# Transformer block: pooling, gated recurrence, memory cross-attention, output and convolutional feed-forward

A Trainium2 kernel in Tile, and a series of changes to it. Each change is traced through the code, then its result is given.

The kernel runs one layer on 1024 prompt tokens and 64 sample tokens with features on the 128 partitions, and splits fp32 operands into high and low F32R parts for the large projections. Generators such as `hgrn`, `xattn` and `pool_mix` are woven between projection matmuls by `weave`, so TensorE, VectorE and ScalarE work on different parts at once. In `hgrn` each head builds its scores level by level: matmuls fill a PSUM `bank` tile, and `copy_predicated` or `act` moves the selected part into `scT` and `scS`, which later matmuls multiply with the values. SBUF tiles come from `const` and from tagged slots in `rowp` and per-stage pools; in stage `in` the four `psB` banks serve all `bank` tiles. Semaphores are generated from the recorded reads and writes of each tile, and `enter` closes one stage's pools before the next opens.

## The inputs

The reference program's inputs, by name, type and shape:

~~~text
x_prompt: float32 [1, 1024, 1024]
x_sample: float32 [8, 8, 1024]
mem_prompt: float32 [1, 256, 1024]
state_pool: float32 [1, 8, 15, 256]
state_hgrn: float32 [1, 8, 4, 128, 128]
state_conv: float32 [1, 8, 2, 2816]
cache_mem_k: float32 [1, 8, 256, 4, 64]
cache_mem_v: float32 [1, 8, 256, 4, 64]
ln1_g: float32 [1, 1024]
w_in: float32 [1, 1024, 2560]
pool_w: float32 [1, 4, 64, 64]
pool_scale: float32 [1, 256]
hgrn_lb_logits: float32 [2, 512]
hgrn_onorm_g: float32 [1, 512]
mem_norm_g: float32 [1, 1024]
w_mem_kv: float32 [1, 1024, 512]
w_out: float32 [1, 1024, 1024]
ln2_g: float32 [1, 1024]
w_up: float32 [1, 1024, 5632]
conv_w: float32 [1, 3, 2816]
conv_b: float32 [1, 2816]
w_down: float32 [1, 2816, 1024]
lnf_g: float32 [1024]
~~~

## The kernel

This version passes the check below. Parts that the changes do not touch are left out, as marked.

~~~python
from contextlib import ExitStack
import numpy as np
import concourse.bass as bass
import concourse.bacc as bacc
import concourse.tile as tile
from concourse import mybir
from concourse.bass_utils import run_bass_kernel_spmd
F32 = mybir.dt.float32
F32R = mybir.dt.float32r
I32 = mybir.dt.int32
U8 = mybir.dt.uint8
AF = mybir.ActivationFunctionType
ALU = mybir.AluOpType
AX = mybir.AxisListType
PSUM = bass.MemoryType.PSUM
D = 1024
NP = 1024
NS = 64
NT = NP + NS
KT = 8
FF = 2816
FT = FF // 128
EPS = 1e-6
RB = 34
HB = 9
MAGIC = 1597463007.0
CH = [(0, 364), (364, 726), (726, 1088)]
NQ = NT // 4
LEVELS = (1, 2, 4, 8, 16, 32, 64)
NG = FT // 2
KH = FT // 2
HELD = 3
AHEAD = 3
V_LN1, V_LN2, V_LNF, V_MEM = 0, 8, 16, 24
V_PS, V_ON, V_LB0, V_LB1 = 32, 34, 38, 42
V_CW, V_CB = 46, 46 + 3 * FT
NV = V_CB + FT
C_ID, C_ONE, C_CNT, C_BLK = 0, 128, 256, 286
NC = 294
def trunk(ctx, tc, I, O):
    nc = tc.nc
    const = ctx.enter_context(tc.tile_pool(name="const", bufs=1))
    rowp = ctx.enter_context(tc.tile_pool(name="rowp", bufs=1))
    now = {}
    stage = [None]
    def enter(name, tmps, cols, banks):
        if stage[0] is not None:
            stage[0].close()
        stage[0] = ExitStack()
        now["wk"] = stage[0].enter_context(tc.tile_pool(name=f"wk_{name}", bufs=1, reuse_waits="tile"))
        now["psA"] = stage[0].enter_context(
            tc.tile_pool(name=f"psA_{name}", bufs=banks, space=PSUM, reuse_waits="tile"))
        if banks < 8:
            now["psB"] = stage[0].enter_context(
                tc.tile_pool(name=f"psB_{name}", bufs=8 - banks, space=PSUM, reuse_waits="tile"))
        now["tmps"], now["cols"], now["name"] = tmps, cols, name
    enter("in", 7, 416, 4)
    mm = nc.tensor.matmul
    act = nc.scalar.activation
    tt = nc.vector.tensor_tensor
    ts = nc.vector.tensor_scalar
    stt = nc.vector.scalar_tensor_tensor
    def row(name, cols=1106, p=128):
        return rowp.tile([p, cols], F32, tag="row", name=name, bufs=RB)
    def hrow(name, cols=512, p=128, dt=F32):
        return now["wk"].tile([p, cols], dt, tag="half", name=name, bufs=HB)
    def tmp(name, cols=None, dt=F32):
        return now["wk"].tile([128, cols or now["cols"]], dt, tag="tmp", name=name, bufs=now["tmps"])
    def tiny(name, cols, p=128):
        return now["wk"].tile([p, cols], F32, tag="tiny", name=name, bufs=12)
    def work(name, tag, bufs, cols, dt=F32):
        return now["wk"].tile([128, cols], dt, tag=tag, name=name, bufs=bufs)
    def bank(name, shape):
        if now["name"] == "down":
            return acc(name, shape)
        return now["psB"].tile(shape, F32, tag="b", name=name)
    def acc(name, shape):
        return now["psA"].tile(shape, F32, tag="a", name=name)
    xr = [row(f"x{k}", NT) for k in range(KT)]
    vec = const.tile([128, NV], F32, name="vec")
    raw0 = [hrow(f"raw0_{i}") for i in range(2)]
    warm = tiny("warm", 1)
    nc.vector.memset(warm, 0.0)
    act(out=warm, in_=warm, func=AF.Exp)
    def load_x(k, c):
        a, b = CH[c]
        nc.sync.dma_start(out=xr[k][:, a:b], in_=I["xT"][:, k, a:b])
    whi0 = rowp.tile([128, 1024], F32R, tag="row", name="whi0", bufs=RB)
    wlo0 = rowp.tile([128, 1024], F32R, tag="row", name="wlo0", bufs=RB)
    nc.scalar.dma_start(out=vec, in_=I["vec"])
    lb = const.tile([128, 4], F32, name="lb")
    hon = const.tile([128, 4], F32, name="hon")
    om = const.tile([128, 4], F32, name="om")
    def lower_bound():
# ... lines 95 to 103 left out
        tt(out=lmx, in0=e0, in1=e1, op=ALU.add)
        nc.vector.reciprocal(out=lmx, in_=lmx)
        tt(out=lb, in0=e0, in1=lmx, op=ALU.mult)
        tt(out=om, in0=e1, in1=lmx, op=ALU.mult)
    def col(v, i):
        return vec[:, v + i:v + i + 1]
    for k in range(KT):
        load_x(k, 0)
        if k == 4:
            lower_bound()
        if k % 2 == 0:
            q = slice(k * 128, k * 128 + 256)
            r = raw0[k // 4][:, k % 4 * 128:k % 4 * 128 + 256]
            nc.sync.dma_start(out=r, in_=I["win"][6][:, q])
            act(out=whi0[:, q], in_=r, func=AF.Copy)
            tt(out=wlo0[:, q], in0=r, in1=whi0[:, q].bitcast(F32), op=ALU.subtract)
    cst = const.tile([128, NC], F32, name="cst")
    msk = const.tile([128, 5 * 64 + 128], U8, name="msk")
    poolw = const.tile([128, 2, 128], F32, name="poolw")
    chist = const.tile([128, FT, 8, 2], F32, name="chist")
    def load_consts():
        nc.sync.dma_start(out=cst, in_=I["cst"])
        yield
        mskf = hrow("mskf", 5 * 64 + 128)
        nc.sync.dma_start(out=mskf, in_=I["msk"])
        nc.gpsimd.tensor_copy(out=msk, in_=mskf)
        yield
    nc.scalar.dma_start(out=poolw, in_=I["poolw"])
    nc.scalar.dma_start(out=chist, in_=I["chist"])
    ident = cst[:, C_ID:C_ID + 128]
    ones = cst[:, C_ONE:C_ONE + 128]
    def col(v, i):
        return vec[:, v + i:v + i + 1]
    stream = []
    def want(src):
        stream.append(src)
        return len(stream) - 1
    split = []
    class Cols:
        def __init__(self, pieces, w):
            self.pieces, self.w = pieces, w
        def __getitem__(self, key):
            i, o = divmod(key[1].start, self.w)
            return self.pieces[i][:, o:o + key[1].stop - key[1].start]
    raws = {}
    def fetch(n):
        if n not in raws:
            raws[n] = work(f"raw{n}", "raw", 2, 1024)
            e = 256 if n < 4 else 1024
            for q in range(0, 1024, e):
                nc.sync.dma_start(out=raws[n][:, q:q + e], in_=stream[n][:, q:q + e])
    def prep(n):
        fetch(n)
        raw = raws.pop(n)
        if n == 1:
            his = [hrow(f"whi{n}_{i}", dt=F32R) for i in range(2)]
            los = [hrow(f"wlo{n}_{i}", dt=F32R) for i in range(2)]
        else:
            his = [work(f"whi{n}", "hi", 2, 1024, F32R)]
            los = [work(f"wlo{n}", "lo", 2, 1024, F32R)]
        w = 1024 // len(his)
        for i, (hi, lo) in enumerate(zip(his, los)):
            p = slice(i * w, i * w + w)
            act(out=hi, in_=raw[:, p], func=AF.Copy)
            tt(out=lo, in0=raw[:, p], in1=hi.bitcast(F32), op=ALU.subtract)
        split.append((Cols(his, w), Cols(los, w)))
    split.append((Cols([whi0], 1024), Cols([wlo0], 1024)))
    def weights(i, ahead=1):
        while len(split) <= min(i + ahead, len(stream) - 1):
            with tc.high_priority():
                prep(len(split))
        return split[i]
    W = {}
    COLS = {"u": 0, "q": 2, "f": 6, "i": 10, "g": 14, "x": 18}
    FIRST = [("f", 0), ("q", 0), ("i", 0), ("f", 1)]
    WIN = [
# ... lines 180 to 186 left out
    def want_in(lst):
        for nm, j in lst:
            W[nm, j] = want(I["win"][COLS[nm] + j])
# ... lines 190 to 194 left out
    def newton(y, v, a, small):
        if small:
            tt(out=a, in0=y, in1=y, op=ALU.mult)
        else:
            act(out=a, in_=y, func=AF.Square)
        stt(out=a, in0=a, scalar=-0.5, in1=v, op0=ALU.mult, op1=ALU.mult)
        stt(out=y, in0=a, scalar=1.5, in1=y, op0=ALU.add, op1=ALU.mult)
    def rsqrt(ss, dim, y, v, a, small=False):
        ts(out=v, in0=ss, scalar1=1.0 / dim, scalar2=EPS, op0=ALU.mult, op1=ALU.add)
        yi = y.bitcast(I32)
        ts(out=yi, in0=v.bitcast(I32), scalar1=1, scalar2=None, op0=ALU.logical_shift_right)
        ts(out=yi, in0=yi, scalar1=-1.0, scalar2=MAGIC, op0=ALU.mult, op1=ALU.add)
        for _ in range(3):
            newton(y, v, a, small)
    class Op:
        def __init__(self, name):
            self.h = self.l = None
            self.name = name
        def get(self, c):
            if self.h is None:
                self.h = rowp.tile([128, NT], F32R, tag="row", name=f"{self.name}h", bufs=RB)
                self.l = rowp.tile([128, NT], F32R, tag="row", name=f"{self.name}l", bufs=RB)
            a, b = CH[c]
            return self.h[:, a:b], self.l[:, a:b]
# ... lines 219 to 227 left out
    def split_scaled(rows, c, g, ops):
        a, b = CH[c]
        for k in range(KT):
            h, l = ops[k].get(c)
            act(out=h, in_=rows[k][:, a:b], func=AF.Copy, scale=col(g, k))
            stt(out=l, in0=rows[k][:, a:b], scalar=col(g, k), in1=h.bitcast(F32), op0=ALU.mult, op1=ALU.subtract)
    class RowStat:
        def __init__(self, name, n):
            self.name, self.n, self.k = name, n, 0
            self.s = tmp(f"{name}s")
# ... lines 238 to 287 left out
    def rstd_chunk(name, rows, c):
        a, b = CH[c]
        st = RowStat(f"{name}{c}", b - a)
        for k in range(KT):
            st.add(rows[k][:, a:b])
        return st.rstd()
    H = [Op(f"h{k}") for k in range(KT)]
# ... lines 295 to 316 left out
    def drain(*gens):
        for g in gens:
            for _ in g:
                pass
    FR, KR, QR, VR = {}, {}, {}, {}
    def head_evac(nm, h):
# ... lines 323 to 329 left out
        def q_(ps, a, b, c):
            Q = QR[h]
            tt(out=Q[:, a:b], in0=ps, in1=R1[:, a:b], op=ALU.mult)
            s = tmp(f"qs{h}{c}")
            act(out=s[:, 0:b - a], in_=Q[:, a:b], func=AF.Sigmoid)
            tt(out=Q[:, a:b], in0=Q[:, a:b], in1=s[:, 0:b - a], op=ALU.mult)
        def i_(ps, a, b, c):
            tt(out=VR[h][:, a:b], in0=ps, in1=R1[:, a:b], op=ALU.mult)
        return {"f": f_, "q": q_, "i": i_}[nm]
    def head_rows(h):
        if h not in FR:
            FR[h], KR[h] = row(f"f{h}", NT), row(f"K{h}", NT)
        QR[h], VR[h] = row(f"Q{h}", NT), row(f"V{h}", NT)
# ... lines 343 to 355 left out
    def memkv():
# ... lines 357 to 360 left out
        for i in range(2):
            mh.append(rowp.tile([128, 1024], F32R, tag="row", name=f"mh{i}", bufs=RB))
            ml.append(rowp.tile([128, 1024], F32R, tag="row", name=f"ml{i}", bufs=RB))
# ... lines 364 to 407 left out
    def pool_rows():
        up = [row(f"up{j}", 1039) for j in range(2)]
        small = rowp.tile([128, 1104], F32, tag="row", name="small", bufs=RB)
# ... lines 411 to 416 left out
    def evac_u(j):
        def f_(ps, a, b, c):
            e = min(b, NP)
            tt(out=up[j][:, 15 + a:15 + e], in0=ps[:, 0:e - a], in1=R1[:, a:e], op=ALU.mult)
            if b > NP:
                tt(out=us[j][:, :, 15:23], in0=ps[:, e - a:b - a].rearrange("p (b l) -> p b l", b=8),
                   in1=R1[:, e:b].rearrange("p (b l) -> p b l", b=8), op=ALU.mult)
        return f_
    def pool_mix():
# ... lines 426 to 431 left out
        for j in range(2):
# ... lines 433 to 449 left out
            for half in range(2):
                P = slice(64 * half, 64 * half + 64)
                lev = nlev - 2 + half
                s, sx = bufs[lev % 2], sb[lev % 2]
                w = float(2 << lev)
                cnt = cst[P, C_CNT + 15 * j:C_CNT + 15 * j + 15]
                tt(out=s[P, 15:30], in0=s[P, 15:30], in1=cnt, op=ALU.mult)
                stt(out=r[P, 0:NP], in0=s[P, 15:1039], scalar=1.0 / w, in1=up[j][P, 15:1039], op0=ALU.mult, op1=ALU.subtract)
                stt(out=r[P, NP:NT].rearrange("p (b l) -> p b l", b=8), in0=sx[P, :, 15:23], scalar=1.0 / w,
                    in1=us[j][P, :, 15:23], op0=ALU.mult, op1=ALU.subtract)
            yield
            for c in range(3):
                a, b = CH[c]
                ps = bank(f"pp{j}{c}", [128, b - a])
                mm(ps, poolw[:, j, :], r[:, a:b], start=True, stop=True)
                act(out=cat[j][:, a:b], in_=ps, func=AF.Copy, scale=col(V_PS, j))
            yield
    def softmax(name, ps, p):
        mx, sm = tiny(f"{name}mx", 2), tiny(f"{name}sm", 2)
        nc.vector.tensor_reduce(out=mx, in_=ps, axis=AX.X, op=ALU.max)
        ts(out=mx, in0=mx, scalar1=-0.125, scalar2=None, op0=ALU.mult)
        for j in range(2):
            act(out=p[:, j, :], in_=ps[:, j, :], func=AF.Exp, bias=mx[:, j:j + 1], scale=0.125, accum_out=sm[:, j:j + 1])
        nc.vector.reciprocal(out=sm, in_=sm)
        for j in range(2):
            ts(out=p[:, j, :], in0=p[:, j, :], scalar1=sm[:, j:j + 1], scalar2=None, op0=ALU.mult)
    def qx_evac(j):
        def f_(ps, a, b, c):
            tt(out=qx[j][:, a:b], in0=ps, in1=R1[:, a:b], op=ALU.mult)
        return f_
    def xattn():
        qs = hrow("qs").rearrange("p (f b c) -> p f b c", f=2, b=8)
        nc.gpsimd.memset(qs, 0.0)
        for ft in range(2):
            cat[6 + ft] = row(f"cat{6 + ft}", NT)
            for half in range(2):
                P = slice(64 * half, 64 * half + 64)
                h = 2 * ft + half
                nc.gpsimd.tensor_copy(out=qs[P, ft, :, h * 8:h * 8 + 8],
                                      in_=qx[ft][P, NP:NT].rearrange("p (b l) -> p b l", b=8))
        ssc = bank("ssc", [128, 2, 256])
        svt = []
        for b in range(8):
            kt_ = hrow(f"skt{b}").rearrange("p (f m) -> p f m", f=2)
            nc.sync.dma_start(out=kt_, in_=I["skT"][b])
            o = 32 * (b % 4)
            for ft in range(2):
                mm(ssc[o:o + 32, b // 4, :], qs[:, ft, b, :], kt_[:, ft, :], start=ft == 0, stop=ft == 1,
                   tile_position=(0, o))
            if b % 2:
                yield
        spr = hrow("spr").rearrange("p (g m) -> p g m", g=2)
        softmax("xs", ssc, spr)
        yield
        stp = bank("stp", [128, 4, 128])
        for i in range(4):
            nc.tensor.transpose(stp[:, i, :], spr[:, i // 2, (i % 2) * 128:(i % 2) * 128 + 128], ident)
        spT = hrow("spT").rearrange("p (g t c) -> p g t c", g=2, t=2)
        act(out=spT, in_=stp.rearrange("p (g t) c -> p g t c", g=2), func=AF.Copy)
        yield
        so = bank("so", [128, 2, 8, 16])
        for b in range(8):
            v_ = hrow(f"svt{b}").rearrange("p (t f) -> p t f", t=2)
            nc.sync.dma_start(out=v_, in_=I["sv"][b])
            for ft in range(2):
                for t in range(2):
                    o = 32 * (b % 4) + 16 * ft
                    mm(so[:, ft, b, :], v_[:, t, ft * 128:ft * 128 + 128], spT[:, b // 4, t, o:o + 16],
                       start=t == 0, stop=t == 1)
            yield
        for ft in range(2):
            for half in range(2):
                P = slice(64 * half, 64 * half + 64)
                act(out=cat[6 + ft][P, NP:NT].rearrange("p (b l) -> p b l", b=8),
                    in_=so[P, ft, :, half * 8:half * 8 + 8], func=AF.Copy)
        yield
        probs = {}
        def scores(n):
            pr = [hrow(f"xp{n}{hf}").rearrange("p (f m) -> p f m", f=2) for hf in range(2)]
            scs = [bank(f"xs{n}{hf}", [128, 2, 256]) for hf in range(2)]
            for ft in range(2):
                for hf in range(2):
                    P = slice(64 * hf, 64 * hf + 64)
                    mm(scs[hf][:, ft, :], qx[ft][P, n * 128:n * 128 + 128], mkT[P, ft, :], start=True, stop=True)
            for hf in range(2):
                softmax(f"x{n}{hf}", scs[hf], pr[hf])
            probs[n] = pr
        scores(0)
        for n in range(8):
# ... lines 539 to 541 left out
            pr = probs.pop(n)
            ps = bank(f"xo{n}", [128, 2, 128])
            pT = [hrow(f"xt{n}{hf}").rearrange("p (f t l) -> p f t l", f=2, t=2) for hf in range(2)]
            for hf in range(2):
                tp = bank(f"xtp{n}{hf}", [128, 4, 128])
                for i in range(4):
                    nc.tensor.transpose(tp[:, i, :], pr[hf][:, i // 2, (i % 2) * 128:(i % 2) * 128 + 128], ident)
                act(out=pT[hf], in_=tp.rearrange("p (f t) l -> p f t l", f=2), func=AF.Copy)
            for ft in range(2):
                for t in range(2):
                    for hf in range(2):
                        h = 2 * ft + hf
                        mm(ps[64 * hf:64 * hf + 64, ft, :], mvt[:, t, h * 64:h * 64 + 64], pT[hf][:, ft, t, :],
                           start=t == 0, stop=t == 1)
            for ft in range(2):
                act(out=cat[6 + ft][:, n * 128:n * 128 + 128], in_=ps[:, ft, :], func=AF.Copy)
            yield
    scT = row("scT", 1024).rearrange("p (n t) -> p n t", n=8)
    nc.gpsimd.memset(scT, 0.0)
    scS = const.tile([64, 64], F32, name="scS")
    nc.gpsimd.memset(scS, 0.0)
    sout = hrow("sout").rearrange("p (h v) -> p h v", h=4)
    TO = {2: 0, 4: 544, 8: 816, 16: 952, 32: 1016, 64: 1048, 128: 1064}
    MD = 5 * 64
    def hgrn(h):
        f, K, Q, V = FR[h], KR[h], QR[h], VR[h]
        dm = msk[:, MD:MD + 128]
        for half in range(2):
            ps = bank(f"dg{h}{half}", [128, 4, 128])
            for i in range(4):
                n = 4 * half + i
                mm(ps[:, i, :], K[:, n * 128:n * 128 + 128], Q[:, n * 128:n * 128 + 128], start=True, stop=True)
            nc.vector.copy_predicated(out=scT[:, 4 * half:4 * half + 4, :],
                                      mask=dm.unsqueeze(1).to_broadcast([128, 4, 128]), data=ps)
        ps = bank(f"dgs{h}", [64, 64])
        mm(ps, K[:, NP:NT], Q[:, NP:NT], start=True, stop=True)
        nc.vector.copy_predicated(out=scS, mask=msk[0:64, MD:MD + 64], data=ps)
        tt(out=Q[:, 0:NT], in0=Q[:, 0:NT], in1=f[:, 0:NT], op=ALU.mult)
        yield
        Vt = row(f"Vt{h}", 1024).rearrange("p (n v) -> p n v", n=8)
        for half in range(2):
            tp = bank(f"vtp{h}{half}", [128, 4, 128])
            for i in range(4):
                n = 4 * half + i
                nc.tensor.transpose(tp[:, i, :], V[:, n * 128:n * 128 + 128], ident)
            act(out=Vt[:, 4 * half:4 * half + 4, :], in_=tp, func=AF.Copy)
        tps = bank(f"vtps{h}", [64, 128])
        nc.tensor.transpose(tps, V[:, NP:NT], ident)
        Vsm = tmp(f"Vsm{h}", 128)
        act(out=Vsm[0:64, :], in_=tps, func=AF.Copy)
        yield
        T = row(f"T{h}", 1072)
        for li, b in enumerate(LEVELS):
            w = NT if b <= 4 else NP
            nb = w // (2 * b)
            Qo = Q[:, 0:NP].rearrange("p (n j two r) -> p n j two r", n=8, two=2, r=b)[:, :, :, 1, :]
            o4 = scT.rearrange("p n (j two r) -> p n j two r", two=2, r=b)[:, :, :, 1, :]
            if b <= 16:
                ps = bank(f"sc{h}_{b}", [128, 8, 64 // b, b])
                for n in range(8):
                    mm(ps[:, n, :, :], K[:, n * 128:n * 128 + 128], Qo[:, n], start=True, stop=True)
                m4 = msk[:, li * 64:li * 64 + 64].rearrange("p (j r) -> p j r", r=b).unsqueeze(1)
                nc.vector.copy_predicated(out=o4, mask=m4.to_broadcast([128, 8, 64 // b, b]), data=ps)
            else:
                nj = 64 // b
                ps = bank(f"sc{h}_{b}", [128, 8, b])
                for n in range(8):
                    for j in range(nj):
                        s0 = 2 * j * b
                        mm(ps[s0:s0 + b, n, :], K[:, n * 128 + s0:n * 128 + s0 + b], Qo[:, n, j, :],
                           start=True, stop=True)
                for j in range(nj):
                    s0 = 2 * j * b
                    act(out=scT[s0:s0 + b, :, s0 + b:s0 + 2 * b], in_=ps[s0:s0 + b], func=AF.Copy)
            if b <= 4:
                pss = bank(f"scs{h}_{b}", [64, 32 // b, b])
                q = Q[:, NP:NT].rearrange("p (j two r) -> p j two r", two=2, r=b)[:, :, 1, :]
                mm(pss, K[:, NP:NT], q, start=True, stop=True)
                o = scS.rearrange("p (j two r) -> p j two r", two=2, r=b)[:, :, 1, :]
                nc.vector.copy_predicated(out=o, mask=msk[0:64, li * 64:li * 64 + 32].rearrange("p (j r) -> p j r", r=b), data=pss)
            Tb = f[:, 0:w] if b == 1 else T[:, TO[b]:TO[b] + w // b]
            Tb = Tb.rearrange("p (j two) -> p j two", two=2)
            Qv = Q[:, 0:w].rearrange("p (j two r) -> p j two r", two=2, r=b)[:, :, 1, :]
            Kv = K[:, 0:w].rearrange("p (j two r) -> p j two r", two=2, r=b)[:, :, 0, :]
            tt(out=Kv, in0=Kv, in1=Tb[:, :, 1].unsqueeze(2).to_broadcast([128, nb, b]), op=ALU.mult)
            tt(out=Qv, in0=Qv, in1=Tb[:, :, 0].unsqueeze(2).to_broadcast([128, nb, b]), op=ALU.mult)
            tt(out=T[:, TO[2 * b]:TO[2 * b] + nb], in0=Tb[:, :, 0], in1=Tb[:, :, 1], op=ALU.mult)
            yield
        S = [None] * 8
        for hf in range(2):
            Kt = hrow(f"Kt{h}{hf}").rearrange("p (n v) -> p n v", n=4)
            tp = bank(f"ktp{h}{hf}", [128, 4, 128])
            for i in range(4):
                n = 4 * hf + i
                nc.tensor.transpose(tp[:, i, :], K[:, n * 128:n * 128 + 128], ident)
            act(out=Kt, in_=tp, func=AF.Copy)
            yield
            us_ = bank(f"U{h}{hf}", [128, 4, 128])
            for i in range(4):
                mm(us_[:, i, :], Kt[:, i, :], Vt[:, 4 * hf + i, :], start=True, stop=True)
            Sh = hrow(f"S{h}{hf}").rearrange("p (n v) -> p n v", n=4)
            for i in range(4):
                n = 4 * hf + i
# ... lines 645 to 647 left out
                if n == 0:
                    nc.vector.tensor_copy(out=dst, in_=us_[:, 0, :])
                else:
                    stt(out=dst, in0=S[n], scalar=T[:, TO[128] + n:TO[128] + n + 1], in1=us_[:, i, :],
                        op0=ALU.mult, op1=ALU.add)
            yield
        tps = bank(f"ktps{h}", [64, 128])
        nc.tensor.transpose(tps, K[:, NP:NT], ident)
        Ks = tmp(f"Ks{h}", 128)
        act(out=Ks[0:64, :], in_=tps, func=AF.Copy)
        o = row(f"o{h}", NT)
        s0 = [hrow(f"s0_{h}{hf}").rearrange("p (b v) -> p b v", b=4) for hf in range(2)]
        for hf in range(2):
            nc.sync.dma_start(out=s0[hf], in_=I["shgrn"][h, hf])
        for hf in range(2):
            ps = bank(f"o{h}{hf}", [128, 4, 128])
            for i in range(4):
                n = 4 * hf + i
                mm(ps[:, i, :], Vt[:, n, :], scT[:, n, :], start=True, stop=n == 0)
                if n > 0:
                    mm(ps[:, i, :], S[n], Q[:, n * 128:n * 128 + 128], start=False, stop=True)
            act(out=o[:, 512 * hf:512 * hf + 512], in_=ps, func=AF.Copy)
            yield
        ps = bank(f"os{h}", [128, 8, 8])
        mm(ps, Vsm[0:64, :], scS, start=True, stop=False, skip_group_check=True)
        for b in range(8):
            mm(ps[:, b, :], s0[b // 4][:, b % 4, :], Q[:, NP + 8 * b:NP + 8 * b + 8], start=False, stop=True,
               skip_group_check=True)
        act(out=o[:, NP:NT], in_=ps, func=AF.Copy)
        yield
        for c in range(3):
            a, b = CH[c]
            n = b - a
            sq = tmp(f"osq{h}{c}")
            act(out=sq[:, 0:n], in_=o[:, a:b], func=AF.Square)
            ss = bank(f"oss{h}{c}", [128, n])
            mm(ss, ones, sq[:, 0:n], start=True, stop=True)
            y, v, t = tmp(f"oy{h}{c}"), tmp(f"ov{h}{c}"), tmp(f"ot{h}{c}")
            rsqrt(ss, 128, y[:, 0:n], v[:, 0:n], t[:, 0:n])
            tt(out=o[:, a:b], in0=o[:, a:b], in1=y[:, 0:n], op=ALU.mult)
            yield
        for hf in range(2):
            Vs = hrow(f"Vs{h}{hf}", 512, 64).rearrange("p (b v) -> p b v", b=4)
            bm = cst[0:64, C_BLK + 4 * hf:C_BLK + 4 * hf + 4].unsqueeze(2).to_broadcast([64, 4, 128])
            tt(out=Vs, in0=Vsm[0:64, :].unsqueeze(1).to_broadcast([64, 4, 128]), in1=bm, op=ALU.mult)
            T8 = T[:, TO[8] + 128 + 4 * hf:TO[8] + 132 + 4 * hf]
            tt(out=s0[hf], in0=s0[hf], in1=T8.unsqueeze(2).to_broadcast([128, 4, 128]), op=ALU.mult)
            us_ = bank(f"Us{h}{hf}", [128, 4, 128])
            mm(us_, Ks[0:64, :], Vs, start=True, stop=True)
            tt(out=s0[hf], in0=s0[hf], in1=us_, op=ALU.add)
            nc.gpsimd.dma_start(out=O["sstate"][h, hf], in_=s0[hf])
        cat[2 + h] = o
        yield
# ... lines 701 to 710 left out
    def weave(units, *fillers, finish=1.0):
        done = [0] * len(fillers)
        for i, u in enumerate(units):
            for t, _ in enumerate(u()):
                part = min(1.0, (4 * i + t + 1) / (finish * 4 * len(units)))
                more = True
                while more:
                    more = False
                    for j, (g, n) in enumerate(fillers):
                        if done[j] < int(part * n + 1e-6):
                            next(g, None)
                            done[j] += 1
                            more = True
    EV = {"f": lambda j: head_evac("f", j), "q": lambda j: head_evac("q", j), "i": lambda j: head_evac("i", j),
          "x": qx_evac, "u": evac_u, "g": g_evac}
    def units(lst, chunk_major=False):
        if chunk_major:
            o = [(nm, j, c) for c in range(3) for nm, j in lst]
        else:
            o = [(nm, j, c) for nm, j in lst for c in range(3)]
        return [lambda nm=nm, j=j, c=c: project(nm, j, c, EV[nm](j)) for nm, j, c in o]
    hg = [hgrn(h) for h in range(4)]
    HS, XS, PS = 20, 31, 9
# ... lines 734 to 742 left out
    qx = [row(f"qx{j}", NT) for j in range(2)]
    weave(units(WIN[2]), (hg[2], HS))
    drain(hg[2])
    xa, pm = xattn(), pool_mix()
    weave(units(WIN[3]), (hg[3], HS), (xa, 16))
    drain(hg[3])
    nc.gpsimd.dma_start(out=O["pstate"], in_=sout)
    up, us, sbs = pool_rows()
    weave(units(WIN[4]), (xa, 10))
    weave(units(WIN[5], True), (pm, PS), (xa, 5), finish=0.7)
    drain(pm, xa)
    enter("ou", 8, NQ, 6)
    order = [2, 3, 4, 5, 6, 7, 0, 1]
    x1d = tc.dram_tile([128, 8, NT], F32, name="x1d")
    fd = tc.dram_tile([128, FT, NT], F32, name="fd")
    def quarter(q, j):
        return (2 * q + j) * NQ, (2 * q + j + 1) * NQ
    xb, CO = {}, {}
    def out_rows(q):
        for kh in range(2):
            for j in range(2):
                t = rowp.tile([128, 4, NQ], F32, tag="row", name=f"xb{q}{kh}{j}", bufs=RB)
                a, b = quarter(q, j)
                nc.sync.dma_start(out=t, in_=I["xT"][:, 4 * kh:4 * kh + 4, a:b])
                xb[q, kh, j] = t
        for k in order:
            t = rowp.tile([128, 2, 2, NQ], F32R, tag="row", name=f"c{k}{q}", bufs=RB)
# ... lines 770 to 773 left out
    def halves(src, name):
        wh = work(f"{name}h", "hi", 3, 512, F32R)
        wl = work(f"{name}l", "lo", 3, 512, F32R)
        act(out=wh, in_=src, func=AF.Copy)
        tt(out=wl, in0=src, in1=wh.bitcast(F32), op=ALU.subtract)
        return wh, wl
    outs = [(q, m, p) for q in range(2) for m in range(8) for p in range(2)]
    oraw, osplit = {}, []
    def out_weights(n):
        while len(osplit) < min(n, len(outs)):
            q, m, p = outs[len(osplit)]
            for m_ in (m, m + 1):
                if (q, m_) not in oraw and m_ < 8:
                    oraw[q, m_] = work(f"or{q}{m_}", "raw", 4, 1024)
                    nc.sync.dma_start(out=oraw[q, m_], in_=I["wout"][m_])
            osplit.append(halves(oraw[q, m][:, 512 * p:512 * p + 512], f"ow{q}{m}{p}"))
    def out_pair(q, sums, fill=iter(())):
        sums.append(row(f"n2s{q}", 4 * NQ).rearrange("p (j i n) -> p j i n", j=2, i=2))
        for m in range(8):
            ps = [acc(f"po{q}{m}{j}", [128, NQ]) for j in range(2)]
            for p in range(2):
                out_weights(16 * q + 2 * m + p + 3)
                wh, wl = osplit[16 * q + 2 * m + p]
                for j in range(2):
                    for i in range(4):
                        w = slice(i * 128, i * 128 + 128)
                        h, l = CO[order[4 * p + i], q][:, 0, j], CO[order[4 * p + i], q][:, 1, j]
                        mm(ps[j], wh[:, w], h, start=p == 0 and i == 0, stop=False)
# ... lines 802 to 810 left out
            if m % 2:
                if m > 1:
                    tt(out=sums[0], in0=sums[0], in1=sq, op=ALU.add)
                for j in range(2):
                    a, b = quarter(q, j)
                    x = xb[q, m // 4, j][:, m % 4 - 1:m % 4 + 1]
                    nc.sync.dma_start(out=x1d[:, m - 1:m + 1, a:b], in_=x)
                    for i in range(2):
                        act(out=x[:, i], in_=x[:, i], func=AF.Copy, scale=col(V_LN2, m - 1 + i))
            next(fill, None)
    XO = {}
    RN = NT - 2 * NQ + 16
    ra = []
    def rms(q, sums):
        offs = (0, 128, NQ - 128)
        ss = bank(f"n2ss{q}", [128, 6])
        for j in range(2):
            for i, o in enumerate(offs):
# ... lines 829 to 831 left out
        with tc.high_priority():
            ts(out=v, in0=ss, scalar1=1.0 / D, scalar2=EPS, op0=ALU.mult, op1=ALU.add)
            act(out=y, in_=v, func=AF.Sqrt)
            nc.vector.reciprocal(out=y, in_=y)
            newton(y, v, t, True)
        yield
        yb = []
        for j in range(2):
            b = bank(f"n2b{q}{j}", [128, NQ])
            for i, o in enumerate(offs):
                lo = o if i < 2 else 256
# ... lines 843 to 846 left out
    def operands(q, sums):
        def new(name):
            return rowp.tile([128, 4, NQ], F32R, tag="row", name=f"{name}{q}", bufs=RB)
        def sub(out, in0, in1):
            tt(out=out, in0=in0, in1=in1, op=ALU.subtract)
        def split_(name, x):
            h, l = new(f"{name}h"), new(f"{name}l")
            act(out=h, in_=x, func=AF.Copy)
            sub(l, x, h.bitcast(F32))
            XO[name, q] = h, l
# ... lines 857 to 861 left out
        def scaled(x, j):
            if q == 0:
                tt(out=x, in0=x, in1=yb[j].unsqueeze(1).to_broadcast([128, 4, NQ]), op=ALU.mult)
        t1 = rowp.tile([128, 4, NQ], F32, tag="row", name=f"T1{q}", bufs=RB)
# ... lines 866 to 900 left out
    def chain(*gens):
        for g in gens:
            yield from g
    def pause(n):
        for _ in range(n):
            yield
# ... lines 907 to 914 left out
    def woven():
        for n in range(8):
            next(first, None)
            if n in (5, 6):
                next(second)
            yield
    out_pair(1, sums[1], woven())
    drain(first)
    cst_out = const.tile([128, FT, 18], F32, name="cst_out")
    def bl(ap):
        return ap.rearrange("p (b l) -> p b l", b=8)
    AW, CW = {}, {}
# ... lines 927 to 934 left out
    def sample(f):
        return bl(CW[f][:, 1026:1106])[:, :, 0:8]
    def pieces(q, j):
        a, b = quarter(q, j)
        if b <= NP:
            return [(slice(0, NQ), a, False)]
        return [(slice(0, NP - a), a, False), (slice(NP - a, NQ), NP, True)]
# ... lines 942 to 973 left out
        def after_p1(q, ps):
            p1[q] = tmp(f"up1{kind}{g}{q}")
            act(out=p1[q], in_=ps, func=AF.Copy)
        def after_p6(q, ps):
            u2[q] = tmp(f"uu2{kind}{g}{q}")
            tt(out=u2[q], in0=p1[q], in1=ps, op=ALU.add)
        def after_p7(q, ps):
            u3[q] = tmp(f"uu3{kind}{g}{q}")
            tt(out=u3[q], in0=p1[q], in1=ps, op=ALU.add)
# ... lines 983 to 1016 left out
    def start_a(g):
        for f in (2 * g, 2 * g + 1):
            AW[f] = row(f"a{f}", 1106)
            nc.gpsimd.memset(AW[f][:, 0:2], 0.0)
            nc.gpsimd.tensor_copy(out=bl(AW[f][:, 1026:1106])[:, :, 0:2], in_=chist[:, f, :, :])
# ... lines 1022 to 1038 left out
    def up_b(g, r, conv):
        up_pair("b", g, r, fill=conv)
        drain(conv)
        for f in (2 * g, 2 * g + 1):
            (nc.gpsimd if g == NG - 1 else nc.sync).dma_start(out=fd[:, f, :], in_=CW[f][:, 0:NT])
# ... lines 1044 to 1047 left out
            def tile_(i, mq, kk):
                t = work(f"ds{k}{i}", "ds", 3, 512)
                nc.sync.dma_start(out=t, in_=I["wdown"][mq, kk])
                return t
# ... lines 1052 to 1089 left out
    HT = 2 * NQ
    warm = tiny("warm2", 1)
    B, GOT = {}, set()
# ... lines 1093 to 1105 left out
    def sub(out, in0, in1):
        tt(out=out, in0=in0, in1=in1, op=ALU.subtract)
    def x1_block(mi, q, t):
        x = rowp.tile([128, 4, NQ], F32, tag="row", name=f"xd{mi}{q}{t}", bufs=RB)
        a, b = (2 * t + q) * NQ, (2 * t + q + 1) * NQ
        nc.sync.dma_start(out=x, in_=x1d[:, 4 * mi:4 * mi + 4, a:b])
        return x
# ... lines 1113 to 1122 left out
    def operand(name, x, k):
        t = rowp.tile([128, 2, HT], F32R, tag="row", name=f"xo{name}{k}", bufs=RB)
        act(out=t[:, 0], in_=x, func=AF.Copy)
        sub(t[:, 1], x, t[:, 0].bitcast(F32))
        return t
    def down_mm(ps, w, x, q, i, start, stop):
        c = slice(i * 128, i * 128 + 128)
        h, l = x[:, 0, q * NQ:q * NQ + NQ], x[:, 1, q * NQ:q * NQ + NQ]
        mm(ps, w[0][:, c], h, start=start, stop=False, skip_group_check=True)
        mm(ps, w[0][:, c], l, start=False, stop=False, skip_group_check=True)
        mm(ps, w[1][:, c], h, start=False, stop=stop, skip_group_check=True)
    steps, ready = [], []
    def plan(name, src, make, ks=range(KH), w=None, x=None):
        for k in ks:
            steps.append((name, src, make, k, w if w is not None else {}, x if x is not None else {}))
# ... lines 1138 to 1167 left out
    def banks(name, qs=(0, 1)):
        return {(q, i): acc(f"p{name}{q}{i}", [128, NQ]) for q in qs for i in range(4)}
    class Stat:
        def __init__(self, name):
            self.st = RowStat(name, NQ)
# ... lines 1173 to 1181 left out
    X, ST = {}, {}
    def stats():
        for q in range(2):
            for t in range(2):
                ST[q, t] = Stat(f"nf{q}{t}")
    def block(mi, t):
        for q in range(2):
            X[mi, q, t] = x1_block(mi, q, t)
# ... lines 1190 to 1210 left out
    def after_p1(q, i, ps):
        if i == 0:
            U1[q] = rowp.tile([128, 4, NQ], F32, tag="row", name=f"U1{q}", bufs=RB)
        with tc.high_priority():
            act(out=U1[q][:, i], in_=ps, func=AF.Copy)
    def after_p6(q, i, ps):
        if i == 0:
            U2[q] = rowp.tile([128, 4, NQ], F32, tag="row", name=f"U2{q}", bufs=RB)
        with tc.high_priority():
            tt(out=U2[q][:, i], in0=U1[q][:, i], in1=ps, op=ALU.add)
    def after_p7(q, i, ps):
        with tc.high_priority():
            tt(out=U1[q][:, i], in0=U1[q][:, i], in1=ps, op=ALU.add)
    def into(mi, t):
        def f_(q, i, ps):
            x = X[mi, q, t][:, i]
            with tc.high_priority():
                tt(out=x, in0=x, in1=ps, op=ALU.add)
            ST[q, t].add(x)
        return f_
    def plain(i, t):
        return lambda k: feature(i, t, k)
    def t3_ahead(k):
        x = feature(1, 0, k)
        sub(feature(0, 1, k), feature(1, 1, k), feature(0, 1, k))
        return x
    def t2(k):
        x = B[0, 0, k]
        tt(out=x, in0=x, in1=B[0, 1, k], op=ALU.add)
        return x
    def t3(k):
        sub(B[1, 0, k], B[1, 0, k], B[0, 0, k])
        return B[0, 1, k]
    def t1(k):
        x = B[0, 0, k]
        sub(x, B[1, 1, k], x)
        return x
# ... lines 1248 to 1255 left out
    def later(n, g):
        for _ in range(n):
            yield
        yield from g
    W11, W12 = (lambda k: I["wdown"][0, k]), (lambda k: I["wdown"][0, KH + k])
    W22 = lambda k: I["wdown"][1, KH + k]
    S = lambda n: (lambda k: sd[:, n, k])
# ... lines 1263 to 1268 left out
    plan("p3", S(3), plain(1, 1))
    plan("p4", W22, lambda k: B[1, 0, k], w=w4, x=x4)
    ps = banks("P")
    product(ps, True, after_p1)
# ... lines 1273 to 1306 left out
    for mi in range(2):
        for i in (0, 2):
            x = X[mi, 1, 0][:, i:i + 2]
            tt(out=x, in0=x, in1=y.unsqueeze(1).to_broadcast([128, 2, NQ]), op=ALU.mult)
            nc.sync.dma_start(out=O["yT"][:, 4 * mi + i:4 * mi + i + 2, a:b], in_=x)
    stage[0].close()
OUTS = {
# ... lines 1314 to 1321 left out
def fm(a):
    t, f = a.shape
    return np.ascontiguousarray(a.reshape(t, f // 128, 128).transpose(2, 1, 0))
def wtiles(w):
    k, m = w.shape
    return np.ascontiguousarray(w.reshape(k // 128, 128, m // 128, 128).transpose(2, 1, 0, 3)).reshape(m // 128, 128, k)
def layout(inp):
    f = {k: np.asarray(v) for k, v in inp.items()}
    A = {}
    A["xT"] = fm(np.concatenate([f["x_prompt"][0], f["x_sample"].reshape(NS, D)], 0))
    A["memT"] = np.ascontiguousarray(fm(f["mem_prompt"][0]).reshape(128, 2, 1024).transpose(1, 0, 2))
    A["wkv"] = np.ascontiguousarray(f["w_mem_kv"][0].reshape(4, 2, 128, 512).transpose(0, 2, 1, 3)).reshape(4, 128, 1024)
    A["win"] = wtiles(f["w_in"][0])
    A["wout"] = np.ascontiguousarray(
        wtiles(f["w_out"][0]).reshape(8, 128, 8, 128)[:, :, [2, 3, 4, 5, 6, 7, 0, 1], :]).reshape(8, 128, 1024)
    A["wup"] = wtiles(f["w_up"][0])
    A["wdown"] = np.ascontiguousarray(f["w_down"][0].reshape(FT, 128, 2, 512).transpose(2, 0, 1, 3))
    v = lambda a: a.reshape(-1, 128).T
    lbl = f["hgrn_lb_logits"]
    cw = f["conv_w"][0].reshape(3, FT, 128).transpose(2, 1, 0).reshape(128, 3 * FT)
    A["vec"] = np.ascontiguousarray(np.concatenate(
        [v(f["ln1_g"][0]), v(f["ln2_g"][0]), v(f["lnf_g"]), v(f["mem_norm_g"][0]), v(f["pool_scale"][0]),
         v(f["hgrn_onorm_g"][0]), v(lbl[0]), v(lbl[1]), cw, v(f["conv_b"][0])], 1))
    cst = np.zeros((128, NC), np.float32)
    cst[:, C_ID:C_ID + 128] = np.eye(128)
    cst[:, C_ONE:C_ONE + 128] = 1.0
    for j in range(2):
        for half in range(2):
            w = 2 << (2 * j + half)
            for t in range(15):
                cst[64 * half:64 * half + 64, C_CNT + 15 * j + t] = w / min(w, t + 1)
    for s in range(64):
        cst[s, C_BLK + s // 8] = 1.0
    A["cst"] = cst
    msk = np.zeros((128, 5 * 64 + 128), np.float32)
    for li, b in enumerate(LEVELS[:5]):
        for j in range(64 // b):
            msk[2 * j * b:2 * j * b + b, li * 64 + j * b:li * 64 + j * b + b] = 1
    msk[:, 320:448] = np.eye(128)
    A["msk"] = msk
    pw = np.zeros((128, 2, 128), np.float32)
    for g in range(4):
        o = 64 * (g % 2)
        pw[o:o + 64, g // 2, o:o + 64] = f["pool_w"][0, g]
    A["poolw"] = pw
    A["chist"] = np.ascontiguousarray(f["state_conv"][0].reshape(8, 2, FT, 128).transpose(3, 2, 0, 1))
    A["phist"] = np.ascontiguousarray(f["state_pool"][0].reshape(8, 15, 2, 128).transpose(3, 2, 0, 1))
    A["skT"] = np.ascontiguousarray(
        f["cache_mem_k"][0].reshape(8, 256, 2, 128).transpose(0, 3, 2, 1))
    A["sv"] = np.ascontiguousarray(
        f["cache_mem_v"][0].reshape(8, 2, 128, 256).transpose(0, 2, 1, 3))
    A["shgrn"] = np.ascontiguousarray(
        f["state_hgrn"][0].reshape(2, 4, 4, 128, 128).transpose(2, 0, 3, 1, 4))
    return A
def build(arrays):
    nc = bacc.Bacc("TRN2", target_bir_lowering=False, num_devices=1)
    I = {k: nc.dram_tensor(f"in_{k}", a.shape, mybir.dt.from_np(a.dtype), kind="ExternalInput").ap()
         for k, a in arrays.items()}
    O = {k: nc.dram_tensor(f"out_{k}", s, F32, kind="ExternalOutput").ap() for k, s in OUTS.items()}
# ... lines 1381 to 1384 left out
def unlayout(r):
    g = lambda k: np.asarray(r[f"out_{k}"]).reshape(OUTS[k])
    y = g("yT").transpose(2, 1, 0).reshape(NT, D)
    pool = g("pool").transpose(2, 1, 0).reshape(135, 256)
    conv = g("conv").transpose(2, 1, 0).reshape(18, FF)
    c = np.ascontiguousarray
    return (
        c(y[:NP]).reshape(1, NP, D),
        c(y[NP:]).reshape(8, 8, D),
        c(pool[:15]).reshape(1, 1, 15, 256),
        c(g("pstate").transpose(1, 0, 2)).reshape(1, 1, 4, 128, 128),
# ... lines 1396 to 1402 left out
def kernel(**inputs):
    arrays = layout(inputs)
    nc = build(arrays)
    r = run_bass_kernel_spmd(nc, [{f"in_{k}": a for k, a in arrays.items()}], core_ids=[0])
    return unlayout(r.results[0])
~~~

## The check

Each version is built for the chip and then run in the instruction-level simulator with its race detector on. The run must end, and the outputs must be finite and agree with the reference within bounds. A version can fail by a data race (a PSUM bank conflict among them), a semaphore race, a deadlock, NaN or inf, wrong values, a read of memory that it has not written, or a refusal by the build. The simulator fills memory that was never written with NaN and refuses most reads of bytes that still belong to an earlier tile. Tile gives a tile its slot at its first write; tiles of one tag take their slots in the order in which the code first writes them, while other ready work may be reordered; a deadlock over slots is found when the kernel is built.

## Change 1, to the kernel above

~~~diff
--- before.py
+++ after.py
@@ -129,7 +129,6 @@
         nc.gpsimd.tensor_copy(out=msk, in_=mskf)
         yield
     nc.scalar.dma_start(out=poolw, in_=I["poolw"])
-    nc.scalar.dma_start(out=chist, in_=I["chist"])
     ident = cst[:, C_ID:C_ID + 128]
     ones = cst[:, C_ONE:C_ONE + 128]
     def col(v, i):
@@ -514,8 +513,9 @@
             for ft in range(2):
                 for t in range(2):
                     o = 32 * (b % 4) + 16 * ft
-                    mm(so[:, ft, b, :], v_[:, t, ft * 128:ft * 128 + 128], spT[:, b // 4, t, o:o + 16],
-                       start=t == 0, stop=t == 1)
+                    for c in range(0, 128, 32):
+                        mm(so[c:c + 32, ft, b, :], v_[:, t, ft * 128 + c:ft * 128 + c + 32], spT[:, b // 4, t, o:o + 16],
+                           start=t == 0, stop=t == 1, tile_position=(0, c))
             yield
         for ft in range(2):
             for half in range(2):
@@ -560,22 +560,25 @@
     nc.gpsimd.memset(scT, 0.0)
     scS = const.tile([64, 64], F32, name="scS")
     nc.gpsimd.memset(scS, 0.0)
+    scC = chist.rearrange("p f b l -> p (f b l)")[:, 0:288].rearrange("p (n c) -> p n c", n=9)
+    nc.gpsimd.memset(scC, 0.0)
     sout = hrow("sout").rearrange("p (h v) -> p h v", h=4)
     TO = {2: 0, 4: 544, 8: 816, 16: 952, 32: 1016, 64: 1048, 128: 1064}
-    MD = 5 * 64
+    MD = 80
+    def blocks(ps, K, Q, at, cols, n=4):
+        for j in range(n):
+            mm(ps[32 * j:32 * j + 32, 0:cols], K[:, at + 32 * j:at + 32 * j + 32], Q(j), start=True, stop=True,
+               tile_position=(0, 32 * j))
     def hgrn(h):
         f, K, Q, V = FR[h], KR[h], QR[h], VR[h]
-        dm = msk[:, MD:MD + 128]
-        for half in range(2):
-            ps = bank(f"dg{h}{half}", [128, 4, 128])
-            for i in range(4):
-                n = 4 * half + i
-                mm(ps[:, i, :], K[:, n * 128:n * 128 + 128], Q[:, n * 128:n * 128 + 128], start=True, stop=True)
-            nc.vector.copy_predicated(out=scT[:, 4 * half:4 * half + 4, :],
-                                      mask=dm.unsqueeze(1).to_broadcast([128, 4, 128]), data=ps)
-        ps = bank(f"dgs{h}", [64, 64])
-        mm(ps, K[:, NP:NT], Q[:, NP:NT], start=True, stop=True)
-        nc.vector.copy_predicated(out=scS, mask=msk[0:64, MD:MD + 64], data=ps)
+        dm = msk[:, MD:MD + 32]
+        ps = bank(f"dg{h}", [128, 8, 32])
+        for n in range(8):
+            blocks(ps[:, n], K, lambda j: Q[:, n * 128 + 32 * j:n * 128 + 32 * j + 32], n * 128, 32)
+        nc.vector.copy_predicated(out=scC[:, 0:8], mask=dm.unsqueeze(1).to_broadcast([128, 8, 32]), data=ps)
+        ps = bank(f"dgs{h}", [64, 32])
+        blocks(ps, K, lambda j: Q[:, NP + 32 * j:NP + 32 * j + 32], NP, 32, 2)
+        nc.vector.copy_predicated(out=scC[0:64, 8], mask=dm[0:64], data=ps)
         tt(out=Q[:, 0:NT], in0=Q[:, 0:NT], in1=f[:, 0:NT], op=ALU.mult)
         yield
         Vt = row(f"Vt{h}", 1024).rearrange("p (n v) -> p n v", n=8)
@@ -598,8 +601,11 @@
             o4 = scT.rearrange("p n (j two r) -> p n j two r", two=2, r=b)[:, :, :, 1, :]
             if b <= 16:
                 ps = bank(f"sc{h}_{b}", [128, 8, 64 // b, b])
+                g = 16 // b
                 for n in range(8):
-                    mm(ps[:, n, :, :], K[:, n * 128:n * 128 + 128], Qo[:, n], start=True, stop=True)
+                    for j in range(4):
+                        mm(ps[32 * j:32 * j + 32, n, g * j:g * j + g, :], K[:, n * 128 + 32 * j:n * 128 + 32 * j + 32],
+                           Qo[:, n, g * j:g * j + g], start=True, stop=True, tile_position=(0, 32 * j))
                 m4 = msk[:, li * 64:li * 64 + 64].rearrange("p (j r) -> p j r", r=b).unsqueeze(1)
                 nc.vector.copy_predicated(out=o4, mask=m4.to_broadcast([128, 8, 64 // b, b]), data=ps)
             else:
@@ -616,7 +622,9 @@
             if b <= 4:
                 pss = bank(f"scs{h}_{b}", [64, 32 // b, b])
                 q = Q[:, NP:NT].rearrange("p (j two r) -> p j two r", two=2, r=b)[:, :, 1, :]
-                mm(pss, K[:, NP:NT], q, start=True, stop=True)
+                for j in range(2):
+                    mm(pss[32 * j:32 * j + 32, g * j:g * j + g, :], K[:, NP + 32 * j:NP + 32 * j + 32],
+                       q[:, g * j:g * j + g], start=True, stop=True, tile_position=(0, 32 * j))
                 o = scS.rearrange("p (j two r) -> p j two r", two=2, r=b)[:, :, 1, :]
                 nc.vector.copy_predicated(out=o, mask=msk[0:64, li * 64:li * 64 + 32].rearrange("p (j r) -> p j r", r=b), data=pss)
             Tb = f[:, 0:w] if b == 1 else T[:, TO[b]:TO[b] + w // b]
@@ -671,8 +679,9 @@
         ps = bank(f"os{h}", [128, 8, 8])
         mm(ps, Vsm[0:64, :], scS, start=True, stop=False, skip_group_check=True)
         for b in range(8):
-            mm(ps[:, b, :], s0[b // 4][:, b % 4, :], Q[:, NP + 8 * b:NP + 8 * b + 8], start=False, stop=True,
-               skip_group_check=True)
+            for c in range(0, 128, 32):
+                mm(ps[c:c + 32, b, :], s0[b // 4][:, b % 4, c:c + 32], Q[:, NP + 8 * b:NP + 8 * b + 8],
+                   start=False, stop=True, skip_group_check=True, tile_position=(0, c))
         act(out=o[:, NP:NT], in_=ps, func=AF.Copy)
         yield
         for c in range(3):
~~~

The change drops the `chist` load, places a zeroed `scC` over `chist` for masked diagonal scores with `MD = 80`, and splits several matmuls into 32-partition tiles. Two things are to be checked: whether every element of `ps` and `pss` that `copy_predicated` reads at levels up to 16 has been written by that tile's matmuls, and whether the diagonal scores put into `scC` reach `scT` and `scS`.

`ps = bank(f"sc{h}_{b}", [128, 8, 64 // b, b])` holds 64 columns for each `n`. For quadrant `j` the new matmuls write groups `g * j:g * j + g` with `g = 16 // b`, which is 16 columns. `copy_predicated` takes `data=ps` whole: in `sc0_1` each partition has 512 elements read and 128 written. The other 384 are not written by this tile's matmuls, and some of them still belong to an earlier tile of that `psB_in` slot, so the read is refused. `dg0` and `dgs0`, read before it, are filled completely by `blocks`. `pss` has the same gap, 16 of 32 columns. The mask selects only written positions, so this read alone would not harm a chip.

The diagonal goes to `out=scC[:, 0:8]`, while `mm(ps[:, i, :], Vt[:, n, :], scT[:, n, :], start=True, stop=n == 0)` reads `scT`, so the diagonal is lost. `chist` is also unloaded: 288 of its 352 elements are `scC`, and 64 are unwritten when `start_a` copies. Both would harm a chip, but both reads follow level 1 of head 0.

Verdict: it reads memory that it has not written, or goes out of bounds.

Result: the version read memory that it had not written, or went out of bounds.

~~~text
RuntimeError: Attempt to read data for psum tensor sc0_1_1040 (id: 31) accessed memory that's potentially conflicting with
  - n12ss_602 (line 76, 
~~~

## Change 2, to the kernel above

~~~diff
--- before.py
+++ after.py
@@ -671,8 +671,9 @@
         ps = bank(f"os{h}", [128, 8, 8])
         mm(ps, Vsm[0:64, :], scS, start=True, stop=False, skip_group_check=True)
         for b in range(8):
-            mm(ps[:, b, :], s0[b // 4][:, b % 4, :], Q[:, NP + 8 * b:NP + 8 * b + 8], start=False, stop=True,
-               skip_group_check=True)
+            for c in range(0, 128, 32):
+                mm(ps[c:c + 32, b, :], s0[b // 4][:, b % 4, c:c + 32], Q[:, NP + 8 * b:NP + 8 * b + 8],
+                   start=False, stop=True, skip_group_check=True, tile_position=(0, c))
         act(out=o[:, NP:NT], in_=ps, func=AF.Copy)
         yield
         for c in range(3):
~~~

The change splits each per-sample state matmul into `os{h}` into four matmuls of 32 output partitions, each with its own `tile_position`. Two things are to be checked: whether each `start=False` matmul adds to the partial sum that the `Vsm`/`scS` matmul left in its quadrant and columns, and whether the `s0` columns `c:c+32`, the output partitions and `tile_position=(0, c)` agree.

`mm(ps, Vsm[0:64, :], scS, start=True, stop=False, skip_group_check=True)` writes 128 partitions by 64 columns of `os{h}`, so the written bits are set for those columns in all four quadrants. Each new matmul writes partitions `c:c + 32` and the 8 columns of `b`, a subset of that output, and the recorded overlap keeps it behind the first. It carries `start=False`; by the Trainium skill's page "PSUM — Partial Sum Buffer" such a matmul clears nothing and adds where the bit is set. The 8 values of `b` and 4 of `c` give 32 disjoint pieces, so every element receives exactly one addition.

`s0[b // 4][:, b % 4, c:c + 32]` has 128 rows to contract and 32 columns. Column `c + m` of the state lands on partition `c + m` of `ps`, where the whole-width matmul put it. The operands start at partition 0 and the output at `c`, which is what `tile_position=(0, c)` says. `act(out=o[:, NP:NT], in_=ps, func=AF.Copy)` then reads 64 complete columns.

Verdict: it passes the check.

Result: the version passed the check.

## Change 3, to the kernel above

~~~diff
--- before.py
+++ after.py
@@ -574,7 +574,9 @@
             nc.vector.copy_predicated(out=scT[:, 4 * half:4 * half + 4, :],
                                       mask=dm.unsqueeze(1).to_broadcast([128, 4, 128]), data=ps)
         ps = bank(f"dgs{h}", [64, 64])
-        mm(ps, K[:, NP:NT], Q[:, NP:NT], start=True, stop=True)
+        for j in range(2):
+            a, c = NP + 32 * j, slice(32 * j, 32 * j + 32)
+            mm(ps[c, c], K[:, a:a + 32], Q[:, a:a + 32], start=True, stop=True, tile_position=(0, 32 * j))
         nc.vector.copy_predicated(out=scS, mask=msk[0:64, MD:MD + 64], data=ps)
         tt(out=Q[:, 0:NT], in0=Q[:, 0:NT], in1=f[:, 0:NT], op=ALU.mult)
         yield
~~~

The change replaces the 64-by-64 sample diagonal matmul into `dgs{h}` with two 32-by-32 matmuls on the diagonal blocks. Two things are to be checked: whether the two blocks cover every position that `msk[0:64, MD:MD + 64]` selects, and whether every element of `ps` that `copy_predicated` reads as `data` has been written since the tile took its slot.

`msk[0:64, MD:MD + 64]` with `MD = 5 * 64` is the top left of `np.eye(128)`, so it selects the positions (s, s) for s from 0 to 63. The matmul with `j` = 0 writes `ps[c, c]` for 0 to 31, and `j` = 1 for 32 to 63. All 64 selected positions lie in these two blocks.

`copy_predicated` takes `data=ps`, which is 64 by 64, or 4096 elements. The two matmuls write 2 times 1024, or 2048. Partitions 0 to 31 in columns 32 to 63, and partitions 32 to 63 in columns 0 to 31, are not written after `dgs0` takes its slot. That slot is one of the four of tag `"b"` in `psB_in`, which all `bank` tiles of stage `in` reuse, so those bytes still belong to the slot's earlier tile. The mask decides what is stored in `scS`, while the whole of `ps` is read, and the read for head 0 is refused. On a chip the stale halves would be masked off, so only the simulator's rule is broken.

Verdict: it reads memory that it has not written, or goes out of bounds.

Result: the version read memory that it had not written, or went out of bounds.

~~~text
RuntimeError: Attempt to read data for psum tensor dgs0_966 (id: 27) accessed memory that's potentially conflicting with
  - n12b_625 (line 76, 
~~~

## Change 4, to the kernel above

~~~diff
--- before.py
+++ after.py
@@ -514,8 +514,9 @@
             for ft in range(2):
                 for t in range(2):
                     o = 32 * (b % 4) + 16 * ft
-                    mm(so[:, ft, b, :], v_[:, t, ft * 128:ft * 128 + 128], spT[:, b // 4, t, o:o + 16],
-                       start=t == 0, stop=t == 1)
+                    for c in range(0, 128, 32):
+                        mm(so[c:c + 32, ft, b, :], v_[:, t, ft * 128 + c:ft * 128 + c + 32], spT[:, b // 4, t, o:o + 16],
+                           start=t == 0, stop=t == 1, tile_position=(0, c))
             yield
         for ft in range(2):
             for half in range(2):
~~~

The change splits each matmul into `so` in `xattn` into four matmuls of 32 output partitions with matching slices of `v_`. Two things are to be checked: whether each `t == 1` matmul finds its own quadrant's `t == 0` result still marked as written, and whether the `v_` columns, the partitions `c:c + 32` of `so` and `tile_position=(0, c)` name the same features.

`so` is `[128, 2, 8, 16]`, 256 fp32 per partition, inside one 2 KiB bank. For one `b` and `ft` the order is `t == 0` at `c` = 0, 32, 64, 96, then `t == 1` at the same four. By the Trainium skill's page "PSUM — Partial Sum Buffer", a `start=True` matmul clears written bits over its bank only in the quadrants it writes. Between the two matmuls of one quadrant stand only matmuls of other quadrants, and accesses to one bank of a tile are kept in order. Each `t == 1` matmul therefore finds its 16 columns marked and adds. The next `ft` or `b` clears bits of finished sums and leaves their data.

Column `m` of `v_[:, t, ft * 128 + c:ft * 128 + c + 32]` is feature `ft * 128 + c + m`, and its product lands on partition `c + m` of `so`. Both operands start at partition 0 and the output at `c`, matching `tile_position=(0, c)`. The four values of `c` fill all 128 partitions that the `act` copies into `cat[6 + ft]` read.

Verdict: it passes the check.

Result: the version passed the check.

## Change 5, on top of change 2

~~~diff
--- before.py
+++ after.py
@@ -514,8 +514,9 @@
             for ft in range(2):
                 for t in range(2):
                     o = 32 * (b % 4) + 16 * ft
-                    mm(so[:, ft, b, :], v_[:, t, ft * 128:ft * 128 + 128], spT[:, b // 4, t, o:o + 16],
-                       start=t == 0, stop=t == 1)
+                    for c in range(0, 128, 32):
+                        mm(so[c:c + 32, ft, b, :], v_[:, t, ft * 128 + c:ft * 128 + c + 32], spT[:, b // 4, t, o:o + 16],
+                           start=t == 0, stop=t == 1, tile_position=(0, c))
             yield
         for ft in range(2):
             for half in range(2):
@@ -570,11 +571,15 @@
             ps = bank(f"dg{h}{half}", [128, 4, 128])
             for i in range(4):
                 n = 4 * half + i
-                mm(ps[:, i, :], K[:, n * 128:n * 128 + 128], Q[:, n * 128:n * 128 + 128], start=True, stop=True)
+                for j in range(4):
+                    a, c = n * 128 + 32 * j, slice(32 * j, 32 * j + 32)
+                    mm(ps[c, i, c], K[:, a:a + 32], Q[:, a:a + 32], start=True, stop=True, tile_position=(0, 32 * j))
             nc.vector.copy_predicated(out=scT[:, 4 * half:4 * half + 4, :],
                                       mask=dm.unsqueeze(1).to_broadcast([128, 4, 128]), data=ps)
         ps = bank(f"dgs{h}", [64, 64])
-        mm(ps, K[:, NP:NT], Q[:, NP:NT], start=True, stop=True)
+        for j in range(2):
+            a, c = NP + 32 * j, slice(32 * j, 32 * j + 32)
+            mm(ps[c, c], K[:, a:a + 32], Q[:, a:a + 32], start=True, stop=True, tile_position=(0, 32 * j))
         nc.vector.copy_predicated(out=scS, mask=msk[0:64, MD:MD + 64], data=ps)
         tt(out=Q[:, 0:NT], in0=Q[:, 0:NT], in1=f[:, 0:NT], op=ALU.mult)
         yield
@@ -598,8 +603,11 @@
             o4 = scT.rearrange("p n (j two r) -> p n j two r", two=2, r=b)[:, :, :, 1, :]
             if b <= 16:
                 ps = bank(f"sc{h}_{b}", [128, 8, 64 // b, b])
+                g = 16 // b
                 for n in range(8):
-                    mm(ps[:, n, :, :], K[:, n * 128:n * 128 + 128], Qo[:, n], start=True, stop=True)
+                    for j in range(4):
+                        mm(ps[32 * j:32 * j + 32, n, g * j:g * j + g, :], K[:, n * 128 + 32 * j:n * 128 + 32 * j + 32],
+                           Qo[:, n, g * j:g * j + g], start=True, stop=True, tile_position=(0, 32 * j))
                 m4 = msk[:, li * 64:li * 64 + 64].rearrange("p (j r) -> p j r", r=b).unsqueeze(1)
                 nc.vector.copy_predicated(out=o4, mask=m4.to_broadcast([128, 8, 64 // b, b]), data=ps)
             else:
@@ -616,7 +624,9 @@
             if b <= 4:
                 pss = bank(f"scs{h}_{b}", [64, 32 // b, b])
                 q = Q[:, NP:NT].rearrange("p (j two r) -> p j two r", two=2, r=b)[:, :, 1, :]
-                mm(pss, K[:, NP:NT], q, start=True, stop=True)
+                for j in range(2):
+                    mm(pss[32 * j:32 * j + 32, g * j:g * j + g, :], K[:, NP + 32 * j:NP + 32 * j + 32],
+                       q[:, g * j:g * j + g], start=True, stop=True, tile_position=(0, 32 * j))
                 o = scS.rearrange("p (j two r) -> p j two r", two=2, r=b)[:, :, 1, :]
                 nc.vector.copy_predicated(out=o, mask=msk[0:64, li * 64:li * 64 + 32].rearrange("p (j r) -> p j r", r=b), data=pss)
             Tb = f[:, 0:w] if b == 1 else T[:, TO[b]:TO[b] + w // b]
~~~

The change splits the `so`, `dg`, `dgs`, `sc` and `scs` matmuls into 32-partition tiles, computing only the diagonal blocks of the score tiles and leaving the masked copies as they were. Two things are to be checked: whether the computed blocks contain every position the `msk` slices select, and whether every element of `ps` and `pss` that `copy_predicated` reads has been written.

`msk[:, MD:MD + 128]` is `np.eye(128)`, and its 64 by 64 corner serves `dgs{h}`; every selected (s, s) lies in a 32 by 32 diagonal block. At level `b` the mask pairs row s with pair s // (2b), and a quadrant's 32 rows hold `g = 16 // b` pairs, the groups `g * j:g * j + g` that are computed. Every selected position is covered.

`dg00` is `[128, 4, 128]`. For each `i` the four matmuls write `ps[c, i, c]`, so a partition receives 32 of 128 columns, 128 of 512 in the tile. `copy_predicated` reads `data=ps` whole, and the other 384 elements per partition are not written; some of them still belong to the tile that held this `psB_in` slot before. That read is refused.

`dgs{h}` (2048 of 4096 elements), `sc{h}_{b}` (16 of 64 columns) and `pss` (16 of 32) repeat the fault, but `hgrn(0)` reads `dg00` first. The masks drop all the unwritten elements, so a chip would not be harmed; the simulator's rule is what breaks.

Verdict: it reads memory that it has not written, or goes out of bounds.

Result: the version read memory that it had not written, or went out of bounds.

~~~text
RuntimeError: Attempt to read data for psum tensor dg00_954 (id: 25) accessed memory that's potentially conflicting with
  - n11b_446 (line 76, 
~~~

## Change 6, to the kernel above

~~~diff
--- before.py
+++ after.py
@@ -560,22 +560,25 @@
     nc.gpsimd.memset(scT, 0.0)
     scS = const.tile([64, 64], F32, name="scS")
     nc.gpsimd.memset(scS, 0.0)
+    scC = chist.rearrange("p f b l -> p (f b l)")[:, 0:288].rearrange("p (n c) -> p n c", n=9)
+    nc.gpsimd.memset(scC, 0.0)
     sout = hrow("sout").rearrange("p (h v) -> p h v", h=4)
     TO = {2: 0, 4: 544, 8: 816, 16: 952, 32: 1016, 64: 1048, 128: 1064}
-    MD = 5 * 64
+    MD = 80
+    def blocks(ps, K, Q, at, cols, n=4):
+        for j in range(n):
+            mm(ps[32 * j:32 * j + 32, 0:cols], K[:, at + 32 * j:at + 32 * j + 32], Q(j), start=True, stop=True,
+               tile_position=(0, 32 * j))
     def hgrn(h):
         f, K, Q, V = FR[h], KR[h], QR[h], VR[h]
-        dm = msk[:, MD:MD + 128]
-        for half in range(2):
-            ps = bank(f"dg{h}{half}", [128, 4, 128])
-            for i in range(4):
-                n = 4 * half + i
-                mm(ps[:, i, :], K[:, n * 128:n * 128 + 128], Q[:, n * 128:n * 128 + 128], start=True, stop=True)
-            nc.vector.copy_predicated(out=scT[:, 4 * half:4 * half + 4, :],
-                                      mask=dm.unsqueeze(1).to_broadcast([128, 4, 128]), data=ps)
-        ps = bank(f"dgs{h}", [64, 64])
-        mm(ps, K[:, NP:NT], Q[:, NP:NT], start=True, stop=True)
-        nc.vector.copy_predicated(out=scS, mask=msk[0:64, MD:MD + 64], data=ps)
+        dm = msk[:, MD:MD + 32]
+        ps = bank(f"dg{h}", [128, 8, 32])
+        for n in range(8):
+            blocks(ps[:, n], K, lambda j: Q[:, n * 128 + 32 * j:n * 128 + 32 * j + 32], n * 128, 32)
+        nc.vector.copy_predicated(out=scC[:, 0:8], mask=dm.unsqueeze(1).to_broadcast([128, 8, 32]), data=ps)
+        ps = bank(f"dgs{h}", [64, 32])
+        blocks(ps, K, lambda j: Q[:, NP + 32 * j:NP + 32 * j + 32], NP, 32, 2)
+        nc.vector.copy_predicated(out=scC[0:64, 8], mask=dm[0:64], data=ps)
         tt(out=Q[:, 0:NT], in0=Q[:, 0:NT], in1=f[:, 0:NT], op=ALU.mult)
         yield
         Vt = row(f"Vt{h}", 1024).rearrange("p (n v) -> p n v", n=8)
~~~

The change computes the diagonal scores as 32-by-32 blocks and copies them under a mask at `MD = 80` into `scC`, a zeroed view of `chist`. Two things are to be checked: whether the diagonal scores reach `scT` and `scS`, from which the outputs are computed, and whether `chist` still holds `I["chist"]` when `start_a` copies from it.

The removed `copy_predicated` calls wrote the diagonal into `scT` and `scS` under an identity mask. The new ones write `scC[:, 0:8]` and `scC[0:64, 8]`, and with `msk` unchanged `MD = 80` falls in the level-2 columns 64 to 127. The level writes into `scT` go through `o4`, which puts second-half columns under first-half rows, and through `scT[s0:s0 + b, :, s0 + b:s0 + 2 * b]`; neither touches row s, column s. The diagonal keeps the zero of `nc.gpsimd.memset(scT, 0.0)`, and that of `scS` likewise. The matmuls of `Vt` with `scT` and of `Vsm` with `scS` then lose each token's own term, in the prompt and in the samples.

`chist` holds 22 times 16, or 352, elements per partition. `scC` is its first 288, so the memset and the masked copies overwrite feature tiles 0 to 17 after the load. `start_a` copies `chist[:, f, :, :]` into `AW[f]`, so the sample histories of 18 of the 22 feature tiles are wrong too. All these values are finite, so the damage appears as wrong outputs.

Verdict: it gives wrong values.

Result: the version gave wrong values.

~~~text
output 0 (1, 1024, 1024): relative error 5.871e-01 (under 2e-2 is asked for); farthest at (0, 0, 41): -23.62415313720703 for 18.97277069091797
output 1 (8, 8, 1024): relative error 7.135e-01 (under 2e-2 is asked for); farthest at (3, 0, 15): -24.828269958496094 for 8.185556411743164
output 2 (1, 1, 15, 256): relative error 4.397e-07 (under 2e-2 is asked for); farthest at (0, 0, 4, 164): -1.9192678928375244 for -1.9192612171173096
output 3 (1, 1, 4, 128, 128): relative error 9.495e-07 (under 2e-2 is asked for); farthest at (0, 0, 3, 14, 51): -4.521328926086426 for -4.521313190460205
output 4 (1, 1, 2, 2816): relative error 5.226e-01 (under 2e-2 is asked for); farthest at (0, 0, 0, 126): 17.723119735717773 for 1.0173596143722534
[cut]
~~~
